# A change to a kernel

A Trainium2 kernel in Tile. Each change is traced through the code before it is run; then its result is given, and at the end why.

## The inputs

From the reference program:

~~~python
D_MODEL = 2048
BATCH = 1
SEQ = 256
DEPTH = 2
GRID_W = 64
CTX_LEN = 256
MIX_WIDTH = D_MODEL
RET_WIDTH = D_MODEL // 4
RET_HEAD_DIM = 128
RET_HEADS = RET_WIDTH // RET_HEAD_DIM
RET_CHUNK = 128
RET_GN_EPS = 1e-5
MLA_WIDTH = D_MODEL // 2
MLA_V = 128
MLA_HEADS = MLA_WIDTH // MLA_V
MLA_NOPE = 128
MLA_ROPE = 64
Q_LORA = D_MODEL // 4
KV_LORA = D_MODEL // 8
ATTN_BLOCK = 128
ROPE_BASE = 10000.0
MLA_SCALE = (MLA_NOPE + MLA_ROPE) ** -0.5
RWKV_WIDTH = D_MODEL // 4
RWKV_HEAD = 64
RWKV_HEADS = RWKV_WIDTH // RWKV_HEAD
RWKV_LORA = 64
RWKV_FEAT = 3 * RWKV_WIDTH + 4 * RWKV_LORA
RWKV_GN_EPS = 64e-5
IN_WIDTHS = (RET_WIDTH, RET_WIDTH, RET_WIDTH, RET_WIDTH,
             Q_LORA, KV_LORA, MLA_ROPE, MLA_WIDTH,
             RWKV_FEAT, RWKV_WIDTH)
N_IN = sum(IN_WIDTHS)
ALPHA = (2 * DEPTH) ** 0.25
OUT_INIT = (8 * DEPTH) ** -0.25
LN_EPS = 1e-5
RMS_EPS = 1e-6
F32 = jnp.float32
kernel_name = 'hybrid_ret_mla_rwkv7_diffusion_block'
~~~

The reference program's inputs, by name, type and shape:

~~~text
x: float32 [1, 256, 2048]
c: float32 [1, 2048]
ctx: float32 [1, 256, 2048]
c_ctx: float32 [2048]
w_ada: float32 [2, 2048, 6144]
b_ada: float32 [2, 6144]
w_in: float32 [2, 2048, 6208]
ret_decay_logit: float32 [2, 2, 4]
ret_gn_g: float32 [2, 512]
mla_q_norm_g: float32 [2, 512]
mla_w_uq: float32 [2, 512, 1536]
mla_kv_norm_g: float32 [2, 256]
mla_w_ukv: float32 [2, 256, 2048]
rwkv_shift_mu: float32 [2, 2, 1792]
rwkv_w0: float32 [2, 2, 512]
rwkv_w2: float32 [2, 2, 64, 512]
rwkv_a0: float32 [2, 2, 512]
rwkv_a2: float32 [2, 2, 64, 512]
rwkv_k_k: float32 [2, 512]
rwkv_k_a: float32 [2, 512]
rwkv_r_k: float32 [2, 8, 64]
rwkv_gn_g: float32 [2, 512]
w_out: float32 [2, 2048, 2048]
ln_g: float32 [2, 2048]
ln_b: float32 [2, 2048]
~~~

## The kernel

This version passes the check below. Parts that the changes do not touch are left out, as marked.

~~~python
import math
from contextlib import ExitStack
import numpy as np
import concourse.bass as bass
import concourse.tile as tile
from concourse import mybir
from concourse._compat import with_exitstack
F32 = mybir.dt.float32
BF16 = mybir.dt.bfloat16
F32R = mybir.dt.float32r
AF = mybir.ActivationFunctionType
ALU = mybir.AluOpType
# ... lines 13 to 16 left out
D = 2048
KT = D // 128
T = 512
NCTX = 256
N_IN = 6208
ALPHA = (2 * L) ** 0.25
LN_EPS = 1e-5
RMS_EPS = 1e-6
RET_EPS = 1e-5
RW_EPS = 64e-5
MLA_SCALE = 192 ** -0.5
RET_SCALE = 128 ** -0.5
# ... lines 29 to 42 stand in the diff
SUBE = ((1,), (1,))
GRAN = 3
MOVE = 1
YE = 10
DUTY = 0.9
RES = 5
YA = 4
CUT = 1
APRE = 1
BEFORE = (12, 0)
ADQ = 0.3
NLATE = 3
NADA = 1
# ... lines 56 to 67 left out
for _n, _w in (("idn", 128), ("blk", 128),
               ("rst", 260), ("val", 8), ("mkf", 128), ("mkb", 128)):
# ... lines 70 to 72 left out
def shape_constants():
# ... lines 74 to 77 left out
    put("idn", np.eye(128))
# ... lines 79 to 87 left out
    put("blk", np.where(m[:, None] // 64 == m[None, :] // 64, 0.5, 0.0))
# ... lines 89 to 96 left out
    put("val", np.tile(np.array([[-CDEC / 2, CDEC / 2, RMS_EPS, -0.5, 0, 0, 0, 0]]), (128, 1)))
# ... lines 98 to 104 left out
for _n, _w in (("mu0", 14), ("mu1", 14), ("w0", 8), ("a0", 8), ("kk", 4), ("ka", 4), ("rk", 4), ("rgn", 4),
# ... lines 106 to 122 left out
def hybrid_kernel(ctx, tc, I, out, dbg=None, layers=L):
# ... lines 124 to 126 left out
    TT = nc.vector.tensor_tensor
    TS = nc.vector.tensor_scalar
    STT = nc.vector.scalar_tensor_tensor
    mm = nc.tensor.matmul
    def copy_a(o, i):
        act(out=o, in_=i, func=AF.Copy)
# ... lines 133 to 136 left out
    wp = ctx.enter_context(tc.tile_pool(name="w", bufs=3))
    stp = ctx.enter_context(tc.tile_pool(name="stg", bufs=NSTG))
# ... lines 139 to 142 left out
    def pbank(shape, name="sm"):
        return psm.tile(shape, F32, tag="sm", name=name)
    cst = cp.tile([128, CST["mkf"][0]], F32, name="cst")
    masks = cp.tile([128, 2, 128], BF16, name="masks")
    def K(name, n=128):
        o, e = CST[name]
        return cst[:n, o:e]
    idn = K("idn")
    def val(i):
        o, _ = CST["val"]
        return cst[:, o + i:o + i + 1]
# ... lines 154 to 160 left out
    with tc.tile_pool(name="ini", bufs=1) as ip:
# ... lines 162 to 166 left out
        act(out=cth, in_=ct, func=AF.Tanh, scale=0.5)
        STT(out=cth, in0=cth, scalar=1.0, in1=ct, op0=ALU.add, op1=ALU.mult)
        nc.vector.memset(scv[:, KT:], 0.0)
        nc.vector.tensor_scalar_mul(out=scv[:, :KT].rearrange("p k a -> p a k"), in0=cth, scalar1=0.5)
        for l in range(layers):
# ... lines 172 to 176 left out
            TS(out=p[:, o + 16:o + 32], in0=p[:, o + 16:o + 32], scalar1=1.0, scalar2=None, op0=ALU.add)
            TT(out=d[:, 0:14], in0=pr("mu0"), in1=pr("mu1"), op=ALU.add)
            TS(out=d[:, 0:14], in0=d[:, 0:14], scalar1=-1.0, scalar2=1.0, op0=ALU.mult, op1=ALU.add)
            TS(out=d[:, 14:30], in0=p[:, PR["w0"][0]:PR["a0"][1]], scalar1=0.5, scalar2=None, op0=ALU.mult)
            TS(out=d[:, 30:34], in0=pr("ka"), scalar1=0.5, scalar2=None, op0=ALU.mult)
            TS(out=d[:, 34:38], in0=pr("ka"), scalar1=-0.5, scalar2=1.0, op0=ALU.mult, op1=ALU.add)
            TS(out=d[:, 38:42], in0=pr("rgn"), scalar1=0.5, scalar2=None, op0=ALU.mult)
            TS(out=d[:, 42:46], in0=pr("retgn"), scalar1=0.5, scalar2=None, op0=ALU.mult)
    def prc(l, name, i):
        o, _ = PR[name]
        return prT[l][:, o + i:o + i + 1]
# ... lines 188 to 207 left out
    loaded, ready = {}, {}
# ... lines 209 to 212 left out
    def ahead(i, store, which, n, make):
        c = 0
        for j in range(i, min(len(pieces), i + 40)):
            if (pieces[j][1] is not None) == which:
                if j not in store:
                    make(j)
                c += 1
                if c == n:
                    return
    def units():
        i = 0
        while True:
            def load(j, tag, bufs):
                src = pieces[j][0]
                loaded[j] = wp.tile([128, src.shape[1], src.shape[2]], F32, tag=tag, name=tag, bufs=bufs)
                dma(out=loaded[j], in_=src)
            def prepare(j):
                ready[j] = pieces[j][1](loaded[j])
            while i >= limit[0] and not looking[0]:
                yield 0.0
# ... lines 233 to 239 stand in the diff
            yield from pieces[i][2](ready[i] if pieces[i][1] else loaded[i])
            i += 1
            pos[0] = i
    def prepare_loaded(load, prepare):
        def f(j):
            if j not in loaded:
                load(j, "raw", NRAW - NHI + 1)
            prepare(j)
        return f
    mainline = units()
    looking = [False]
# ... lines 251 to 253 left out
    def settle(us):
        for d in deferred:
            d[0] -= us
# ... lines 257 to 269 left out
    def M(what):
        credit[0] += FILL[now[0]][what] if isinstance(what, str) else what
        while credit[0] > 0:
            t = next(mainline)
            if t == 0.0:
                settle(credit[0])
                credit[0] = 0.0
                return
            credit[0] -= t
            settle(t)
# ... lines 280 to 286 left out
    def mm3(ps, ah, al, bh, bl, first, last):
        mm(ps, lhsT=ah, rhs=bh, start=first, stop=False)
        mm(ps, lhsT=ah, rhs=bl, start=False, stop=False)
        mm(ps, lhsT=al, rhs=bh, start=False, stop=last)
    def split_act(dst_h, dst_l, src):
        act(out=dst_h, in_=src, func=AF.Copy)
        TT(out=dst_l, in0=src, in1=dst_h.bitcast(F32), op=ALU.subtract)
    def sc(k):
        return scv[:, k:k + 16, :].rearrange("p k a -> p (k a)")
    def ada_part(ps):
        part = stp.tile([128, 512], F32, tag="stg", name="apart")
        copy_a(part[:, :ps.shape[1]], ps)
        return part
    def ada_end(l, f0, ps, part, n=4, which=None):
        for q in which or range(n):
            nc.tensor.transpose(ps[:, 128 * q:128 * q + 128], part[:, 128 * q:128 * q + 128], idn)
# ... lines 303 to 306 left out
        nc.vector.tensor_reduce(out=s4[:, :n], in_=ps[:, :128 * n].rearrange("p (q g u) -> p q u g", g=4, u=32)[:, :, 0:2],
                                axis=AX.X, op=ALU.add)
        TT(out=adaT[l][:, f0:f0 + n, :], in0=s4[:, :n],
           in1=prT[l][:, o:o + n].unsqueeze(2).to_broadcast([128, n, 2]), op=ALU.add)
    def ada_first(l, f0, n, xp):
# ... lines 312 to 315 left out
        for kc in range(0, KT, h):
            raw = xp.tile([128, h, cn], F32, tag="xraw", name="xraw", bufs=4)
            dma(out=raw, in_=wv[:, kc:kc + h, 128 * f0:128 * f0 + cn])
            if APRE:
                M("a0")
            for q in range(h):
                g = (kc + q) % 4
                mm(ps[32 * g:32 * g + 32, :cn], lhsT=sc(kc + q), rhs=raw[:, q], start=(kc + q < 4),
                   stop=(kc + q >= KT - 4))
            if not APRE:
                M("a0")
        part = ada_part(ps[:, :cn])
        M("a1")
        ada_end(l, f0, ps, part, n)
    def ada_pieces(l, b):
        wv = I["w_ada"][l].rearrange("(k p) c -> p k c", p=128)
        st = {}
        def use(raw, k):
# ... lines 334 to 336 left out
            for g in range(4):
                mm(st["ps"][32 * g:32 * g + 32, :], lhsT=sc(k + g), rhs=raw[:, g], start=(k == 0),
# ... lines 339 to 348 left out
    for n, k in (("g", 16), ("cq", 4), ("ckv", 2), ("kr", 1), ("rq", 4), ("rk", 4), ("rv", 4), ("yr", 4), ("ya", 8), ("yw", 4)):
# ... lines 350 to 354 left out
    def group(l, pairs, steps, sub, held=0, part=False):
        wv = I["w_in"][l].rearrange("(k p) c -> p k c", p=128)
        ps, acc = {}, {}
        def use(st, p, k0, cn):
            o = 0
            for i, (w, lat, ev) in enumerate(pairs[p][1]):
                a = NCTX if lat else 0
                keep = p < held or not part
                k1, k2 = (0, KT) if keep else [r for r in steps if r[0] <= k0 < r[1]][0]
                if k0 == k1:
                    shape = [128, T - a]
                    ps[p, i] = pbank(shape, "pmx") if p < held else pm.tile(shape, F32, tag="pm", name="pm")
                for q, (hi, lo) in enumerate(st):
                    k = k0 + q
                    H = state["H", l][k]
                    for n, (x, y) in enumerate(((hi, 0), (hi, 1), (lo, 0))):
                        mm(ps[p, i][:w], lhsT=x[:, o:o + w], rhs=H[y][:, a:], start=(k == k1 and n == 0),
# ... lines 372 to 376 left out
                if k == k2 - 1:
# ... lines 378 to 380 left out
                    elif k1 == 0:
                        acc[p, i] = state["part"].tile([128, T - a], F32, tag=f"ac{p}{i}", name="pacc", bufs=1)
                        copy_a(acc[p, i], b)
                    else:
                        TT(out=acc[p, i], in0=b, in1=acc[p, i], op=ALU.add)
# ... lines 386 to 388 left out
        todo = []
        for k1, k2 in steps:
            for p, (col, tiles) in enumerate(pairs):
                cn = sum(t[0] for t in tiles)
                h = min(k2 - k1, 512 // cn)
                for k0 in range(k1, k2, h):
                    eng = sub(k0 // h)
                    todo.append((wv[:, k0:k0 + h, col:col + cn], lambda raw, eng=eng: split(raw, wp, NHI, eng),
                                 lambda st, p=p, k0=k0, cn=cn: use(st, p, k0, cn)))
        return todo
    def feat_specs(l, hf):
        last = l == L - 1
        specs = []
        for n in range(3):
            def ev(j, n=n):
                return lambda: ev_feat(l, 4 * n + 2 * hf + j, state["ft", l, hf][n][:, j])
            specs.append((C_FEAT + 512 * n + 256 * hf, [(128, last and n == 0, ev(j)) for j in range(2)]))
# ... lines 406 to 408 left out
    def plan():
        for l in range(layers):
# ... lines 411 to 418 left out
            def tiles(name, n, w=128, lat=False, sc_=1.0):
                return [[(w, lat, lambda i=i + q, l=l: ev_scr(name, l, i, scale=sc_, w=w)) for q in range(min(2, n))]
# ... lines 421 to 431 left out
            proj("kv", (C_CKV, tiles("ckv", 2)[0]), (C_KR, tiles("kr", 1, 64)[0]))
# ... lines 433 to 479 left out
    def make_H(l, z, k, sca, sft):
        if isinstance(z, list):
            ps = pm.tile([128, T], F32, tag="pm", name="hT")
            for t in range(4):
                nc.tensor.transpose(ps[:, t * 128:(t + 1) * 128], z[t][:, k * 128:(k + 1) * 128], idn)
# ... lines 485 to 488 left out
        hf = stp.tile([128, T], F32, tag="stg", name="hf")
        for g, sl in ((1, slice(0, NCTX)), (0, slice(NCTX, T))):
            act(out=H[0][:, sl], in_=ps[:, sl], func=AF.Identity, scale=sca[:, k, g:g + 1], bias=sft[:, k, g:g + 1])
            TS(out=hf[:, sl], in0=ps[:, sl], scalar1=sca[:, k, g:g + 1], scalar2=sft[:, k, g:g + 1], op0=ALU.mult,
               op1=ALU.add)
        TT(out=H[1], in0=hf, in1=H[0].bitcast(F32), op=ALU.subtract)
    def ev_scr(name, l, i, lat=False, scale=1.0, w=128):
        def f(ps):
            n = ps.shape[1]
            s = stp.tile([128, T], F32, tag="stg", name="stg")
            act(out=s[:w, :n], in_=ps, func=AF.Copy, scale=scale)
            nc.sync.dma_start(out=scr[name, l][i, :w, T - n:], in_=s[:w, :n])
        return f
    def ev_gate(l, i):
        def f(ps):
# ... lines 504 to 506 left out
            act(out=t[:, :n], in_=ps, func=AF.Tanh, scale=0.5)
            STT(out=s[:, :n], in0=t[:, :n], scalar=1.0, in1=ps, op0=ALU.add, op1=ALU.mult)
            nc.sync.dma_start(out=scr["g", l][i, :, T - n:], in_=s[:, :n])
        return f
    def ev_feat(l, i, dst, tanh=False):
        def f(ps):
            n = ps.shape[1]
            psv = ps.rearrange("p (s t) -> p s t", t=NCTX)
            dv = dst[:, T - n:].rearrange("p (s t) -> p s t", t=NCTX)
            act(out=dv, in_=psv, func=AF.Copy, scale=dpc(l, i))
            e = NCTX - 1
            STT(out=dv[:, :, 1:], in0=psv[:, :, :e], scalar=prc(l, "mu0", i), in1=dv[:, :, 1:], op0=ALU.mult,
                op1=ALU.add)
            STT(out=dv[:, :, :e], in0=psv[:, :, 1:], scalar=prc(l, "mu1", i), in1=dv[:, :, :e], op0=ALU.mult,
                op1=ALU.add)
# ... lines 522 to 524 left out
    def rwkv(rp, l, last):
        twl, al = state["lora", l]
        hs = lambda h: slice(64 * h, 64 * h + 64)
        v4 = lambda ap: ap.rearrange("p (c t) -> p c t", t=64)
        chain = lambda: tc.high_priority(offset=HPO)
        half, Z = {}, [None, None]
        def open_half(hf):
            run_to(f"lora{l}" if hf == 0 else f"fB{l}")
            kF = state["ft", l, hf][1]
            h = half[hf] = dict(kk=rp.tile([128, 2, T], F32, tag="kkF", name="kkF", bufs=1),
                                w2=rp.tile([128, 2, 256], F32, tag="w2t", name="w2t", bufs=1), sq=[])
            for q, src in ((0, "rwkv_w2"), (1, "rwkv_a2")):
# ... lines 537 to 556 stand in the diff
                self.need = not (last and self.seg == 0)
                self.NY = 128 if self.need else 64
                self.s0 = self.seg * NCTX
                self.sg = slice(self.s0, self.s0 + NCTX)
                self.c0 = 2 * self.hf
                self.F = state["ft", l, self.hf]
                self.AR, self.pC, self.bf = {}, {}, {}
        def prepare(S, d, j):
# ... lines 565 to 571 stand in the diff
            hp0 = 64 * d
            cs = slice(j * 128, j * 128 + 128)
# ... lines 574 to 580 stand in the diff
            nc.gpsimd.memset(w[:, :, :, 0], 0.0)
            thv = th[:, 0].rearrange("p (c t) -> p c t", t=64)
            act(out=w[:, 0, :, 1:65], in_=thv, func=AF.Exp, scale=-CDEC / 2, bias=val(0))
            act(out=w[:, 1, :, 1:65], in_=thv, func=AF.Exp, scale=CDEC / 2, bias=val(1))
            for q in range(2):
                wq = w[:, q].rearrange("p c t -> p (c t)")
                nc.vector.tensor_tensor_scan(out=wq, data0=wq, data1=K("rst"), initial=0.0, op0=ALU.mult,
                                             op1=ALU.add)
            Px, Pi, Ri = w[:, 0, :, 0:64], w[:, 0, :, 1:65], w[:, 1, :, 1:65]
            nc.gpsimd.tensor_copy(out=pc[:, j], in_=w[:, 0, :, 64])
            kkv = v4(fwd(h["kk"][:, j, sg]))
            STT(out=ar[:, j, :, 0:64], in0=Px, scalar=-1.0, in1=kkv, op0=ALU.mult, op1=ALU.mult)
            PT = nc.gpsimd.tensor_tensor if RP else TT
            if S.need:
                if d == 0:
                    PT(out=ar[:, j, :, 64:128], in0=Pi, in1=v4(rF[:, j, sg]), op=ALU.mult)
# ... lines 597 to 603 stand in the diff
            STT(out=bf[:, :, 0], in0=bf[:, :, 0], scalar=0.5, in1=Ri, op0=ALU.mult, op1=ALU.mult)
            tn, rn = (ta[:, :, ::-1], Ri[:, :, ::-1]) if d else (ta, Ri)
            kn = v4(kF[:, j, sg])
            TS(out=kx, in0=tn, scalar1=dpc(l, 30 + c), scalar2=dpc(l, 34 + c), op0=ALU.mult, op1=ALU.add)
            TT(out=kx, in0=kx, in1=kn[:, ::-1, :] if d else kn, op=ALU.mult)
            PT(out=kx, in0=kx, in1=rn, op=ALU.mult)
        ORDER = [(d, j) for d in range(2) for j in range(2)]
        def grams(S, d, j):
            ar, bf, mk, NY = S.AR[d], S.bf[d, j], masks[:, d], S.NY
            gps = [pbank([128, 4, 128], "gram") for p in range(2)]
            for i in range(4):
                for p in range(2):
                    hsl = slice(64 * p, 64 * p + 64)
                    mm(gps[p][:, i, :NY], lhsT=bf[hsl, i].rearrange("p a t -> p (a t)"),
                       rhs=ar[hsl, j, i, :NY], start=True, stop=True)
            for p in range(2):
                with chain():
                    TT(out=S.G[:, d, :, 2 * j + p, :NY], in0=gps[p][:, :, :NY],
                       in1=mk[:, :NY].unsqueeze(1).to_broadcast([128, 4, NY]), op=ALU.mult)
            bs = rp.tile([128, 4, 128], F32, tag="bs", name="bs", bufs=1)
            nc.gpsimd.tensor_tensor(out=bs, in0=bf.rearrange("p c a t -> p c (a t)"),
                                    in1=S.pC[d][:, j].unsqueeze(2).to_broadcast([128, 4, 128]), op=ALU.mult)
            return bs
        def token_major(S, d, j, bs):
            tp = pbank([128, 4, 128], "bkT")
            for i in range(4):
                nc.tensor.transpose(tp[:, i], bs[:, i], idn)
            act(out=S.BK[d][:, :, j, :], in_=tp, func=AF.Copy)
        def inverse_blocks(S):
# ... lines 633 to 639 stand in the diff
                        nc.vector.transpose(out=m[bs], in_=Gr[bs, :, 32 * b + 16 * n:32 * b + 16 * n + 16]
                                            .rearrange("p r t -> p t r"))
# ... lines 642 to 650 stand in the diff
                    n = 16 - r0
                    tmp = rp.tile([128, 256], F32, tag="W", name="stmp", bufs=4)
                    h = (s // 2 if s > 1 else 0) if CUT else 0
                    parts = [(h, s), (0, h)] if h else [(0, s)]
                    tvs = [tmp[:, n * a:n * b].rearrange("p (a b) -> p a b", b=b - a) for a, b in parts]
                    for tv, (a, b) in zip(tvs, parts):
                        TT(out=tv, in0=W32[:, r0:, s:s + 1].to_broadcast([128, n, b - a]),
                           in1=Mt[s // 16][:, s % 16:s % 16 + 1, a:b].to_broadcast([128, n, b - a]), op=ALU.mult)
                    for tv, (a, b) in zip(tvs, parts):
                        TT(out=W32[:, r0:, a:b], in0=W32[:, r0:, a:b], in1=tv, op=ALU.add)
                for b in range(2):
                    bs = slice(32 * b, 32 * b + 32)
                    for q in range(2):
                        nc.vector.transpose(out=Gr[bs, :, bs].rearrange("p r t -> p t r")[:, q::2],
                                            in_=W32[64 * q + 32 * b:64 * q + 32 * b + 32])
# ... lines 666 to 672 stand in the diff
            def quadrants(name, product, target):
                ps = [pbank([128, 8, 32], name) for d in range(2)]
                qs = [slice(32 * c, 32 * c + 32) for c in range(4)]
                for k in range(8):
                    for c in range(4):
                        lhs, rhs = product(8 * c + k)
                        mm(ps[c // 2][qs[c], k], lhsT=lhs, rhs=rhs, start=True, stop=True)
                with chain():
                    for n in range(2):
                        copy_a(target(n), ps[0][qs[n]])
                        nc.vector.tensor_copy(out=target(2 + n), in_=ps[1][qs[2 + n]])
                M(name)
            quadrants("pA", lambda r: (Gr[lo, r, hi], TA[r // 16][lo, r % 16]),
                      lambda c: TA[c // 2][hi, 8 * (c % 2):8 * (c % 2) + 8])
            quadrants("pB", lambda r: (TA[r // 16][hi, r % 16], Gr[hi, r, hi]),
                      lambda c: Gr[lo, 8 * c:8 * c + 8, hi])
        def scan(S, hook):
# ... lines 690 to 697 stand in the diff
            uz = [pbank([128, 512], "uz") for d in range(2)]
            W = [None, None]
            def values(d, i):
                flat = vF.rearrange("p j t -> p (j t)")
                for j in range(2):
                    a = T * j + s0 + 64 * (3 - i if d else i)
                    if a:
                        nc.tensor.transpose(uz[d][:, 128 * j:128 * j + 128], flat[:, a - 64:a + 64], idn)
                    else:
                        mm(uz[d][64:128, 128 * j:128 * j + 128], lhsT=flat[:, 0:64], rhs=idn, start=True, stop=True)
                W[d] = rp.tile([128, 256], F32, tag="W", name="W", bufs=4)
                with chain():
                    nc.vector.tensor_copy(out=W[d][64:128], in_=uz[d][64:128, 0:256])
            halves = (slice(0, 64), slice(64, 128)) if need else (slice(0, 64),)
            def from_values(d, i):
                for h in range(4):
                    for r in halves:
                        mm(xy[d][r, hs(h)], lhsT=G[d][64:128, i, h, r], rhs=W[d][64:128, hs(h)],
                           start=(h == 0 and d == 0), stop=(Z[d] is None and h == 3 and d == 1 and r.start == 0))
            def decayed(d, i):
                with chain():
                    nc.gpsimd.tensor_tensor(out=Zc[:, d], in0=Z[d],
                                            in1=pC[d][:, :, i:i + 1].to_broadcast([128, 2, 128]), op=ALU.mult)
# ... lines 721 to 725 left out
            M("zp")
            for d in range(2):
                from_values(d, 0)
            for i in range(4):
                for d in range(2):
                    if Z[d] is not None:
                        for j in range(2):
                            for r in halves:
                                mm(xy[d][r, 128 * j:128 * j + 128], lhsT=AR[d][:, j, i, r], rhs=Z[d][:, j, :],
                                   start=False, stop=(d == 1 and j == 1 and r.start == 0))
                with chain():
                    copy_a(Y[0:64, i % 2::2, :], xyt[0:64])
                hook(f"A{i}")
                M("xy")
                for d in range(2):
                    for h in range(4):
                        mm(uz[d][0:64, hs(h)], lhsT=G[d][0:64, i, h, 0:64], rhs=Y[0:64, 2 * d + i % 2, hs(h)],
                           start=True, stop=True)
                    with chain():
                        copy_a(W[d][0:64], uz[d][0:64, 0:256])
                M("u")
                if not (S.seg == 1 and i == 3):
                    for d in range(2):
                        zp = uz[d][:, 256:384].rearrange("p (j e) -> p j e", j=2)
                        for h in range(4):
                            j, p = divmod(h, 2)
                            mm(zp[hs(p), j], lhsT=BK[d][:, i, j, hs(p)], rhs=W[d][:, hs(h)], start=True, stop=True)
                        Zn = Zb[d][i % 2]
                        with chain():
                            for p in range(2):
                                if Z[d] is None:
                                    nc.vector.tensor_copy(out=Zn[hs(p), :, hs(p)], in_=zp[hs(p)])
                                else:
                                    TT(out=Zn[hs(p), :, hs(p)], in0=Zc[hs(p), d, :, hs(p)], in1=zp[hs(p)], op=ALU.add)
                        Z[d] = Zn
                        if i < 3:
                            decayed(d, i + 1)
                if need:
                    for d in range(2):
                        for h in range(4):
                            mm(xy[d][64:128, hs(h)], lhsT=G[d][0:64, i, h, 64:128], rhs=W[d][0:64, hs(h)], start=False,
# ... lines 767 to 773 stand in the diff
                    for d in range(2):
                        values(d, i + 1)
# ... lines 776 to 784 stand in the diff
            yq = Y[64:128].rearrange("p c (h e) -> p (c h) e", e=64)
            sm = rp.tile([128, 4, 16], F32, tag="gst", name="gst", bufs=1)
            mean, var, rs = sm[64:128, 0], sm[64:128, 1], sm[64:128, 2]
            PT = nc.gpsimd.tensor_tensor if RP else TT
            nc.vector.tensor_reduce(out=mean, in_=yq, axis=AX.X, op=ALU.add)
# ... lines 790 to 796 stand in the diff
            nc.gpsimd.tensor_tensor(out=rs, in0=var, in1=val(3)[64:128].to_broadcast([64, 16]), op=ALU.pow)
            PT(out=yq, in0=yq, in1=rs.unsqueeze(2).to_broadcast([64, 16, 64]), op=ALU.mult)
            S.rkk = stp.tile([128, 2, NCTX], F32, tag="rkk", name="rkk", bufs=1)
            for j in range(2):
                STT(out=S.rkk[:, j], in0=rF[:, j, sg], scalar=prc(l, "rk", S.c0 + j), in1=kF[:, j, sg],
                    op0=ALU.mult, op1=ALU.mult)
        def finish(S):
            vF, Y, sg, rkk, c0 = S.F[2], S.Y, S.sg, S.rkk, S.c0
            yp = pbank([128, 2, 256], "yT")
            for j in range(2):
                for c in range(4):
                    nc.tensor.transpose(yp[:, j, 64 * c:64 * c + 64], Y[64:128, c, 128 * j:128 * j + 128],
                                        idn[64:128, 64:128])
            bp = pbank([128, 2, NCTX], "bp")
            for j in range(2):
                mm(bp[:, j], lhsT=K("blk"), rhs=rkk[:, j], start=True, stop=True)
            TT(out=rkk, in0=vF[:, :, sg], in1=bp, op=ALU.mult)
            for j in range(2):
                STT(out=rkk[:, j], in0=yp[:, j], scalar=dpc(l, 38 + c0 + j), in1=rkk[:, j], op0=ALU.mult,
                    op1=ALU.add)
            nc.sync.dma_start(out=scr["yw", l][c0:c0 + 2, :, sg].rearrange("k p t -> p k t"), in_=rkk)
        Zb = None
# ... lines 819 to 831 stand in the diff
                Zb = [[rp.tile([128, 2, 128], F32, tag=f"Zb{d}{q}", name=f"Zb{d}{q}") for q in range(2)]
                      for d in range(2)]
                for d in range(2):
                    for q in range(2):
                        nc.gpsimd.memset(Zb[d][q], 0.0)
            S.G = rp.tile([128, 2, 4, 4, 128], F32, tag="G", name="G", bufs=1)
            S.BK = [rp.tile([128, 4, 2, 128], F32, tag="BK", name="BK", bufs=2) for d in range(2)]
            copies = []
            for d, j in ORDER:
                bs = grams(S, d, j)
                copies.append(lambda d=d, j=j, bs=bs: token_major(S, d, j, bs))
                M("gram")
# ... lines 844 to 873 stand in the diff
    def reload(mp, name, l, i0, n, tag, lat=False, w=128, bufs=1):
        a = NCTX if lat else 0
        t = mp.tile([128, n, T], F32, tag=tag, name=tag, bufs=bufs)
        nc.sync.dma_start(out=t[:w, :, a:], in_=scr[name, l][i0:i0 + n, :w, a:].rearrange("k p t -> p k t"))
        return t
    def gated_y(mp, l, Y, i, lat):
        a = NCTX if lat else 0
        k = KORDER[i]
        Y[i] = new_H(i, "Y")
        slot = i
        name, i = ("yr", k) if k < 4 else (("ya", k - 4) if k < 12 else ("yw", k - 12))
        yf = reload(mp, name, l, i, 1, "yl", lat, bufs=2)[:, 0, a:]
        g = reload(mp, "g", l, k, 1, "gl", lat, bufs=2)[:, 0, a:]
        TT(out=yf, in0=yf, in1=g, op=ALU.mult)
        split_act(Y[slot][0][:, a:], Y[slot][1][:, a:], yf)
    def mla(mp, l, last):
        a = NCTX if last else 0
# ... lines 891 to 894 left out
        kr = tmp("kr")
        for q in range(2):
            nc.sync.dma_start(out=kr[64 * q:64 * q + 64], in_=scr["kr", l][0, 0:64, :])
        def pair(n, tag):
            return [mp.tile([128, n, T], F32R, tag=tag + p, name=tag + p, bufs=1) for p in ("h", "l")]
        def rope(x):
            lt = x[:, NCTX:]
            sw = pbank([128, NCTX], "sw")
            mm(sw, lhsT=rot[:, 0:128], rhs=lt, start=True, stop=True)
            t = mp.tile([128, NCTX], F32, tag="half", name="ropet", bufs=2)
            TT(out=t, in0=sw, in1=rot[:, 384:640], op=ALU.mult)
            TT(out=lt, in0=lt, in1=rot[:, 128:384], op=ALU.mult)
            TT(out=lt, in0=lt, in1=t, op=ALU.add)
        M("kr")
        rope(kr)
        krh, krl = (mp.tile([128, T], F32R, tag="kr" + p, name="kr" + p, bufs=1) for p in ("h", "l"))
        split_act(krh, krl, kr)
        ones = mp.tile([128, NCTX], F32, tag="half", name="ones", bufs=2)[:, 0:128]
# ... lines 913 to 919 left out
        for name, n, g in (("ckv", 2, "kvn"), ("cq", 4, "qn")):
# ... lines 921 to 925 left out
            ss = pbank([128, T], "rss")
            for i in range(n):
                sq = tmp("sqm")
                act(out=sq[:, b:], in_=xr[i][:, b:], func=AF.Square)
                M("rss")
                mm(ss[:, b:], lhsT=ones, rhs=sq[:, b:], start=(i == 0), stop=(i == n - 1))
            rt = tmp("rt")
            act(out=rt[:, b:], in_=ss[:, b:], func=AF.Sqrt, scale=1.0 / (128 * n), bias=val(2))
            nc.vector.reciprocal(out=rt[:, b:], in_=rt[:, b:])
            hi, lo = nrm[name] = pair(n, name)
            for i in range(n):
                xn = tmp("xn")
                STT(out=xn[:, b:], in0=xr[i][:, b:], scalar=prc(l, g, i), in1=rt[:, b:], op0=ALU.mult, op1=ALU.mult)
                split_act(hi[:, i, b:], lo[:, i, b:], xn[:, b:])
        M("rms")
# ... lines 941 to 943 left out
        def project(h0):
            kn, qn = pair(2, "kn"), pair(2, "qn")
            st = kw.pop(h0)
            for h in range(2):
                ps = pbank([128, T], "pj")
# ... lines 949 to 959 left out
            ps = pbank([128, T], "pj")
            queries(ps, st, 0)
            qr = tmp("qr")
            copy_a(qr[:, a:], ps[:, a:])
            def rotary():
                rope(qr)
                for h in range(2):
                    hs, os = slice(64 * h, 64 * h + 64), slice(64 - 64 * h, 128 - 64 * h)
                    act(out=qrs[h][hs, a:], in_=qr[hs, a:], func=AF.Copy)
                    TT(out=qrs[h][os, a:], in0=qr[hs, a:], in1=qrs[h][hs, a:].bitcast(F32), op=ALU.subtract)
# ... lines 970 to 972 left out
            for h in range(2):
                ps = pbank([128, T], "pj")
# ... lines 975 to 985 left out
            for t in range(0, 4, 2):
                ps = pbank([128, 2, 256], "pj")
                for q in range(2):
                    ts = slice(128 * (t + q), 128 * (t + q) + 128)
                    for k in range(2):
                        mm(ps[:, q], lhsT=kh[:, k, ts], rhs=st[k][0], start=(k == 0), stop=False)
                        mm(ps[:, q], lhsT=kl[:, k, ts], rhs=st[k][0], start=False, stop=False)
                        mm(ps[:, q], lhsT=kh[:, k, ts], rhs=st[k][1], start=False, stop=(k == 1))
# ... lines 994 to 996 left out
        def scores(h, lat, qt):
            kn, qn, qrs, _ = heads[h - h % 2]
            p = h % 2
            nk = T if lat else NCTX
            q0 = NCTX * lat + 128 * qt
            qs = slice(q0, q0 + 128)
            s = pbank([128, nk], "s")
            mm(s, lhsT=qn[0][:, p, qs], rhs=kn[0][:, p, :nk], start=True, stop=False)
            mm(s, lhsT=qn[0][:, p, qs], rhs=kn[1][:, p, :nk], start=False, stop=False)
            mm(s, lhsT=qn[1][:, p, qs], rhs=kn[0][:, p, :nk], start=False, stop=False)
            mm(s, lhsT=qrs[p][:, qs], rhs=krh[:, :nk], start=False, stop=False)
            mm(s, lhsT=qrs[p][:, qs], rhs=krl[:, :nk], start=False, stop=True)
            stt = mp.tile([128, 4], F32, tag="sst", name="sst", bufs=3)
            nc.vector.reduce_max(out=stt[:, 0:1], in_=s, axis=AX.X)
            TS(out=stt[:, 1:2], in0=stt[:, 0:1], scalar1=-MLA_SCALE, scalar2=None, op0=ALU.mult)
            Pm = tmp("Pm")
            act(out=Pm[:, :nk], in_=s, func=AF.Exp, scale=MLA_SCALE, bias=stt[:, 1:2], accum_out=stt[:, 2:3])
            nc.vector.reciprocal(out=stt[:, 3:4], in_=stt[:, 2:3])
            TS(out=Pm[:, :nk], in0=Pm[:, :nk], scalar1=stt[:, 3:4], scalar2=0.5, op0=ALU.mult, op1=ALU.mult)
            return Pm
        for _ in project(0):
            M("pj")
        for h0 in range(0, 8, 2):
            nextp = project(h0 + 2) if h0 < 6 else iter(())
            def idle(n, what):
                for _ in range(n):
                    next(nextp, None)
                M(what)
            blocks = [(h0 + h, lat) for lat in ((1,) if last else (1, 0)) for h in range(2)]
            nxt = [scores(*blocks[0], qt) for qt in range(2)]
            M("s0")
            for n, (h, lat) in enumerate(blocks):
                Ps, nxt = nxt, []
                nk = T if lat else NCTX
# ... lines 1031 to 1035 left out
                M("s")
                PT = [mp.tile([128, 4, NCTX], F32R, tag="PT" + p, name="PT" + p, bufs=1) for p in ("h", "l")]
                for kp in range(nk // 256):
                    tp = pbank([128, 2, NCTX], "pT")
                    for k in range(2):
                        for qt in range(2):
                            kk = 2 * kp + k
                            nc.tensor.transpose(tp[:, k, 128 * qt:128 * qt + 128],
                                                Ps[qt][:, 128 * kk:128 * kk + 128], idn)
                    split_act(PT[0][:, 2 * kp:2 * kp + 2, :], PT[1][:, 2 * kp:2 * kp + 2, :], tp)
# ... lines 1046 to 1049 left out
                M("av")
                av = pbank([128, NCTX], "av")
# ... lines 1052 to 1054 left out
                yo = mp.tile([128, NCTX], F32, tag="half", name="yo", bufs=2)
                copy_a(yo, av)
                nc.sync.dma_start(out=scr["ya", l][h, :, NCTX * lat:NCTX * lat + NCTX], in_=yo)
            for _ in nextp:
                M("pj")
        M("end")
    def ret_decay(mp, l):
        lg = mp.tile([128, 8], F32, tag="lg", name="lg", bufs=1)
        nc.sync.dma_start(out=lg, in_=I["ret_decay_logit"][l].rearrange("d h -> (d h)").unsqueeze(0)
                            .to_broadcast([128, 8]))
        e, q, z2, s = (mp.tile([128, 8], F32, tag=f"lg{i}", name=f"lg{i}", bufs=1) for i in range(4))
        TS(out=e, in0=lg, scalar1=-1.0, scalar2=None, op0=ALU.mult)
        TT(out=e, in0=e, in1=lg, op=ALU.min)
        act(out=e, in_=e, func=AF.Exp)
        TS(out=q, in0=e, scalar1=2.0, scalar2=None, op0=ALU.add)
        nc.vector.reciprocal(out=q, in_=q)
        TT(out=q, in0=q, in1=e, op=ALU.mult)
        TT(out=z2, in0=q, in1=q, op=ALU.mult)
        nc.vector.memset(s, 1.0 / 19)
        for n in (17, 15, 13, 11, 9, 7, 5, 3, 1):
            TT(out=s, in0=s, in1=z2, op=ALU.mult)
            TS(out=s, in0=s, scalar1=1.0 / n, scalar2=None, op0=ALU.add)
        TT(out=s, in0=s, in1=q, op=ALU.mult)
        TS(out=q, in0=lg, scalar1=0.0, scalar2=None, op0=ALU.min)
        STT(out=lg, in0=s, scalar=-2.0, in1=q, op0=ALU.mult, op1=ALU.add)
        return lg
    def retention(mp, l, last):
        a = NCTX if last else 0
# ... lines 1083 to 1087 left out
        def head(h):
            E = mp.tile([128, 2, 640], F32, tag="E", name="E", bufs=1 if last else 2)
            for d in range(2):
                act(out=E[:, d], in_=dst[:, d], func=AF.Exp, scale=lg[:, 4 * d + h:4 * d + h + 1])
            nc.vector.tensor_tensor(out=E, in0=E, in1=dst[:, 2:4], op=ALU.mult)
            Dm = mp.tile([128, 2, T], F32, tag="Dm", name="Dm", bufs=2)
            for j in range(2):
                o = 128 * j
                TT(out=Dm[:, j, 0:256], in0=E[:, 0, 128 - o:384 - o], in1=E[:, 1, 384 - o:640 - o], op=ALU.add)
                TT(out=Dm[:, j, 256:512], in0=E[:, 0, 384 - o:640 - o], in1=E[:, 1, 128 - o:384 - o], op=ALU.add)
# ... lines 1098 to 1101 left out
            vp = pbank([128, 4, 128], "rvT")
            for t in range(4):
                nc.tensor.transpose(vp[:, t], vf[:, 128 * t:128 * t + 128], idn)
            v = mp.tile([128, 4, 128], F32, tag="rvt", name="rvt", bufs=2)
            copy_a(v, vp)
            SD = mp.tile([128, 2, T], F32, tag="SD", name="SD", bufs=2)
            SL = mp.tile([128, 2, NCTX], F32, tag="SL", name="SL", bufs=2)
            for j in range(2):
                s = pbank([128, T], "rs")
                mm(s[:, a:], lhsT=k[:, 128 * j:128 * j + 128], rhs=q[:, a:], start=True, stop=True)
                TT(out=SD[:, j, a:], in0=s[:, a:], in1=Dm[:, j, a:], op=ALU.mult)
# ... lines 1113 to 1158 left out
    def out_proj(zp, l, last):
        Y, z, own = {}, {}, {}
# ... lines 1161 to 1174 left out
        def use(st, cb, i):
# ... lines 1176 to 1204 left out
            if cb == 3 and i >= KT - NLATE:
# ... lines 1206 to 1208 left out
                todo = late
            else:
                todo = [(i, st[0])]
# ... lines 1212 to 1282 left out
        k = fp.tile([128, 2, T], F32, tag="kF", name="kF")
# ... lines 1284 to 1293 left out
    def layer(l, fpc, fp):
        now[0] = l
        last = l == L - 1
        with tc.tile_pool(name=f"rw{l}", bufs=1) as rp:
# ... lines 1298 to 1305 left out
        with tc.tile_pool(name=f"ml{l}", bufs=1) as mp:
            mla(mp, l, last)
        run_to(f"ret{l}")
        if last:
            with tc.tile_pool(name=f"z{l}", bufs=1) as zp:
# ... lines 1311 to 1315 left out
                with tc.tile_pool(name=f"re{l}", bufs=1) as mp:
# ... lines 1317 to 1321 left out
                with tc.tile_pool(name="fin", bufs=1) as fin:
# ... lines 1323 to 1336 left out
        with tc.tile_pool(name=f"re{l}", bufs=1) as mp:
# ... lines 1338 to 1340 left out
        with tc.tile_pool(name=f"z{l}", bufs=1) as zp:
# ... lines 1342 to 1377 left out
    with tc.tile_pool(name="xin", bufs=1) as xp:
# ... lines 1379 to 1411 left out
~~~

## The check

Each version is built for the chip and then run in the instruction-level simulator with its race detector on. The run must end, and the outputs must be finite and agree with the reference within bounds. A version can fail by a data race, a semaphore race, a deadlock, NaN or inf, wrong values, a read of memory that it has not written, or a refusal by the build. The simulator fills memory that was never written with NaN and refuses most reads of bytes that still belong to an earlier tile. Tile gives a tile its slot at its first write; tiles of one tag take their slots in the order in which the code first writes them, while other ready work may be reordered; a deadlock over slots is found when the kernel is built.

## Change 1, to the kernel above

~~~diff
--- before.py
+++ after.py
@@ -29,14 +29,14 @@
 CDEC = math.exp(-0.5)
 FILL = [
     dict(zq=0.7, end0=17.28, a0=3.38, a1=0.7, ada=2.41, begin=3.59, sq=2.6, nr=8.0, z0=5.0,
-         gram=0.7, tp=0.4, inv0=0.07, inv1=29.0, pA=1.2, pB=1.2, xy=0.6, u=0.5, zp=0.5,
+         gram=0.7, tp=0.4, inv0=0.7, inv1=14.0, inv2=15.0, pA=1.2, pB=1.2, xy=0.6, u=0.5, zp=0.5,
          kr=8.65, rss=3.69, rms=7.04, pj=1.74, rope=3.02, s0=5.05, s=0.47, av=1.41, s1=1.5, end=5.5, ret0=0.85,
          ret=2.09),
     dict(zq=0.2, end0=15.71, ada=6.79, begin=9.04, sq=1.32, nr=8.31, z0=5.0, gram=0.5, tp=0.3,
-         inv0=0.7, inv1=27.0, pA=1.2, pB=1.2, xy=0.68, u=0.45, zp=0.55, kr=9.24, rss=1.71, rms=3.8,
+         inv0=0.7, inv1=14.0, inv2=13.0, pA=1.2, pB=1.2, xy=0.68, u=0.45, zp=0.55, kr=9.24, rss=1.71, rms=3.8,
          pj=0.14, rope=2.75, s0=3.42, s=0.0, av=0.0, s1=0.49, end=0.82, ret0=0.45, ret=1.57),
 ]
-NRAW = 7
+NRAW = 9
 HPO = 300
 RP = True
 NHI = 4
@@ -233,7 +233,7 @@
             if i not in held:
                 ahead(i, ready, True, NHI, prepare_loaded(load, prepare))
             ahead(i, loaded, True, NRAW, lambda j: load(j, "raw", NRAW - NHI + 1))
-            ahead(i, loaded, False, NADA, lambda j: load(j, "raw2", 1))
+            ahead(i, loaded, False, NADA, lambda j: load(j, "raw2", NADA + 1))
             looking[0] = False
             while i >= limit[0]:
                 yield 0.0
@@ -537,20 +537,27 @@
                 nc.sync.dma_start(out=h["w2"][:, q, :],
                                   in_=I[src][l].rearrange("d r c -> (d r) c")[:, 256 * hf:256 * hf + 256])
             for j in range(2):
-                sq = rp.tile([128, T], F32, tag="tb", name="sq", bufs=4)
+                sq = rp.tile([128, T], F32, tag="tb", name="sq", bufs=6)
                 act(out=sq, in_=kF[:, j], func=AF.Square, scale=prc(l, "kk", 2 * hf + j))
                 h["sq"].append(sq)
-        def unit_keys(hf):
+        def key_norms(hf):
+            h = half[hf]
+            ss = pbank([128, 2, 4, 2], "ss")
+            for j in range(2):
+                for t in range(4):
+                    mm(ss[:, j, t], lhsT=h["sq"][j][:, 128 * t:128 * t + 128], rhs=K("blk")[:, 0:128:64], start=True,
+                       stop=True)
+            h["rn"] = rp.tile([128, 2, 4, 2], F32, tag="rn", name="rn", bufs=1)
+            TS(out=h["rn"], in0=ss, scalar1=2.0, scalar2=1e-24, op0=ALU.mult, op1=ALU.max)
+            nc.gpsimd.tensor_tensor(out=h["rn"], in0=h["rn"], in1=val(3).to_broadcast([128, 16]), op=ALU.pow)
+        def unit_keys(hf, j):
             kF, h = state["ft", l, hf][1], half[hf]
-            for j in range(2):
-                ss = pbank([128, T], "ss")
-                mm(ss, lhsT=K("blk"), rhs=h["sq"][j], start=True, stop=True)
-                nr = rp.tile([128, T], F32, tag="tb", name="nr", bufs=4)
-                act(out=nr, in_=ss, func=AF.Sqrt, scale=2.0)
-                TS(out=nr, in0=nr, scalar1=1e-12, scalar2=None, op0=ALU.max)
-                nc.vector.reciprocal(out=nr, in_=nr)
-                STT(out=h["kk"][:, j], in0=kF[:, j], scalar=prc(l, "kk", 2 * hf + j), in1=nr, op0=ALU.mult,
-                    op1=ALU.mult)
+            nr = pbank([128, T], "nr")
+            for t in range(4):
+                nc.tensor.transpose(nr[:, 128 * t:128 * t + 128],
+                                    h["rn"][:, j, t].unsqueeze(2).to_broadcast([128, 2, 64]), idn)
+            STT(out=h["kk"][:, j], in0=kF[:, j], scalar=prc(l, "kk", 2 * hf + j), in1=nr, op0=ALU.mult,
+                op1=ALU.mult)
         class Segment:
             def __init__(self, n):
                 self.n, (self.hf, self.seg) = n, divmod(n, 2)
@@ -565,7 +572,7 @@
             rF, kF, vF = S.F
             h = half[S.hf]
             if d not in S.AR:
-                S.AR[d] = rp.tile([128, 2, 4, 128], F32, tag="AR", name="AR", bufs=4)
+                S.AR[d] = rp.tile([128, 2, 4, 128], F32, tag="AR", name="AR", bufs=3)
                 S.pC[d] = rp.tile([128, 2, 4], F32, tag="pC", name="pC", bufs=4)
             ar, pc, sg, c = S.AR[d], S.pC[d], S.sg, S.c0 + j
             fwd = (lambda ap: ap[:, ::-1]) if d else (lambda ap: ap)
@@ -574,7 +581,7 @@
             z = pbank([128, 2, NCTX], "z")
             mm(z[:, 0], lhsT=h["w2"][hp0:hp0 + 64, 0, cs], rhs=twl[hp0:hp0 + 64, sg], start=True, stop=True)
             mm(z[:, 1], lhsT=h["w2"][hp0:hp0 + 64, 1, cs], rhs=al[hp0:hp0 + 64, sg], start=True, stop=True)
-            th = rp.tile([128, 2, NCTX], F32, tag="tb", name="th", bufs=4)
+            th = rp.tile([128, 2, NCTX], F32, tag="tb", name="th", bufs=6)
             act(out=fwd(th[:, 0]), in_=z[:, 0], func=AF.Tanh, scale=0.5, bias=dpc(l, 14 + 4 * d + c))
             act(out=fwd(th[:, 1]), in_=z[:, 1], func=AF.Tanh, scale=0.5, bias=dpc(l, 22 + 4 * d + c))
             w = rp.tile([128, 2, 4, 65], F32, tag="w", name="w", bufs=2)
@@ -597,7 +604,7 @@
                 else:
                     rr = v4(rF[:, j, sg])[:, ::-1, :]
                     PT(out=ar[:, j, :, 64:128], in0=Pi[:, :, ::-1], in1=rr, op=ALU.mult)
-            bf = S.bf[d, j] = rp.tile([128, 4, 2, 64], F32, tag="bf", name="bf", bufs=4)
+            bf = S.bf[d, j] = rp.tile([128, 4, 2, 64], F32, tag="tb", name="bf", bufs=6)
             ta = v4(th[:, 1])
             kx = bf[:, :, 1]
             STT(out=bf[:, :, 0], in0=ta, scalar=1.0, in1=kkv, op0=ALU.add, op1=ALU.mult)
@@ -633,7 +640,7 @@
             Gr = S.G.rearrange("p d i h c -> p (d i h) c")
             Mt = {}
             for n in (1, 0):
-                m = rp.tile([128, 16, 32], F32, tag="tb", name="Mt", bufs=4)
+                m = rp.tile([128, 16, 32], F32, tag="tb", name="Mt", bufs=6)
                 for b in range(2):
                     bs = slice(32 * b, 32 * b + 32)
                     with chain():
@@ -642,9 +649,10 @@
                         copy_a(m[64 + 32 * b:96 + 32 * b], m[bs])
                 Mt[n] = m
             W32 = rp.tile([128, 16, 32], F32, tag="bs", name="S", bufs=1)
-            nc.gpsimd.memset(W32, 0.0)
-            for q in range(2):
-                nc.gpsimd.memset(W32[64 * q:64 * q + 64].rearrange("p a b -> p (a b)")[:, q:512:34], 1.0)
+            with chain():
+                nc.gpsimd.memset(W32, 0.0)
+                for q in range(2):
+                    nc.gpsimd.memset(W32[64 * q:64 * q + 64].rearrange("p a b -> p (a b)")[:, q:512:34], 1.0)
             with chain():
                 for s in range(31, 0, -1):
                     r0 = s // 2
@@ -666,7 +674,7 @@
         def inverse_rest(S):
             Gr = S.G.rearrange("p d i h c -> p (d i h) c")
             lo, hi = slice(0, 32), slice(32, 64)
-            TA = [rp.tile([128, 16, 32], F32, tag="tb", name="TA", bufs=4) for d in range(2)]
+            TA = [rp.tile([128, 16, 32], F32, tag="tb", name="TA", bufs=6) for d in range(2)]
             for d in range(2):
                 with chain():
                     nc.vector.transpose(out=TA[d][lo], in_=Gr[lo, 16 * d:16 * d + 16, lo])
@@ -690,8 +698,7 @@
             rF, kF, vF = S.F
             s0, need, AR, BK, pC = S.s0, S.need, S.AR, S.BK, S.pC
             G = [S.G[:, d] for d in range(2)]
-            Y = S.Y = rp.tile([128, 4, 256], F32, tag="Y", name="Y", bufs=2)
-            Yb = [rp.tile([128, 2, 256], F32, tag="tb", name="Yb", bufs=4) for n in range(2)] if need else None
+            Y = S.Y = rp.tile([128, 4, 256], F32, tag="Y", name="Y", bufs=1)
             Zc = rp.tile([128, 2, 2, 128], F32, tag="bs", name="Zc", bufs=1)
             xyt = pbank([128, 2, 256], "xy")
             xy = [xyt[:, d] for d in range(2)]
@@ -767,7 +774,10 @@
                                stop=(d == 1 and h == 3))
                     for d in range(2):
                         c = 3 - i if d else i
-                        copy_a(Yb[c // 2][64:128, c % 2] if d else Y[64:128, c], xy[d][64:128])
+                        if i < 2:
+                            copy_a(Y[64:128, c], xy[d][64:128])
+                        else:
+                            TT(out=Y[64:128, c], in0=Y[64:128, c], in1=xy[d][64:128], op=ALU.add)
                 if i < 3:
                     hook(f"B{i}")
                     M("zq")
@@ -776,9 +786,6 @@
                     M("zp")
                     for d in range(2):
                         from_values(d, i + 1)
-            if need:
-                for n in range(2):
-                    TT(out=Y[64:128, 2 * n:2 * n + 2], in0=Y[64:128, 2 * n:2 * n + 2], in1=Yb[n][64:128], op=ALU.add)
         def norm(S):
             rF, kF, vF = S.F
             Y, sg = S.Y, S.sg
@@ -790,7 +797,7 @@
             TS(out=mean, in0=mean, scalar1=1.0 / 64, scalar2=None, op0=ALU.mult)
             PT(out=yq, in0=yq, in1=mean.unsqueeze(2).to_broadcast([64, 16, 64]), op=ALU.subtract)
             for n in range(0, 16, 8):
-                y2 = rp.tile([128, 8, 64], F32, tag="tb", name="y2", bufs=4)
+                y2 = rp.tile([128, 8, 64], F32, tag="tb", name="y2", bufs=6)
                 act(out=y2[64:128], in_=yq[:, n:n + 8], func=AF.Square)
                 nc.vector.tensor_reduce(out=var[:, n:n + 8], in_=y2[64:128], axis=AX.X, op=ALU.add)
             TS(out=var, in0=var, scalar1=1.0 / 64, scalar2=RW_EPS, op0=ALU.mult, op1=ALU.add)
@@ -819,13 +826,14 @@
         M("begin")
         open_half(0)
         M("sq")
-        unit_keys(0)
+        key_norms(0)
         M("nr")
-        S = Segment(0)
+        for j in range(2):
+            unit_keys(0, j)
+        S, before = Segment(0), None
         for d, j in ORDER:
             prepare(S, d, j)
             M("z0")
-        before, normed = None, None
         for n in range(4):
             if S.seg == 0:
                 Z[:] = [None, None]
@@ -844,30 +852,30 @@
                 if len(copies) > 1:
                     copies.pop(0)()
                 M("tp")
+            if before:
+                norm(before)
             inverse_blocks(S)
             M("inv0")
             copies.pop()()
-            if normed:
-                finish(normed)
-                normed = None
             M("inv1")
+            if before:
+                finish(before)
+            M("inv2")
             inverse_rest(S)
             N, todo = Segment(n + 1) if n < 3 else None, {}
             if N:
                 us = [lambda d=d, j=j: prepare(N, d, j) for d, j in ORDER]
                 if N.seg:
-                    todo = dict(zip(("A0", "B0", "B1", "B2"), us))
+                    todo = dict(zip(("A0", "A1", "A2", "B2"), us))
                 else:
-                    todo = dict(zip(("A1", "B1", "A2", "B2"), us))
+                    todo = dict(zip(("B1", "A2", "B2", "A3"), us))
                     todo["S"] = lambda: open_half(N.hf)
-                    todo["A0"] = lambda: unit_keys(N.hf)
-            if before:
-                todo["A3"] = lambda: norm(before)
+                    todo["A0"] = lambda: key_norms(N.hf)
+                    todo["B0"] = lambda: unit_keys(N.hf, 0)
+                    todo["A1"] = lambda: unit_keys(N.hf, 1)
             scan(S, lambda at: todo[at]() if at in todo else None)
-            normed, before = before, S if S.need else None
+            before = S if S.need else None
             S = N
-        if normed:
-            finish(normed)
         norm(before)
         M("end0")
         finish(before)
~~~

### Trace

1. Hunks in order.
- `FILL`: `inv0`, `inv1` altered, new key `inv2` in both dicts. `NRAW` 7 to 9, so tag `raw` has 6 slots instead of 4.
- `raw2` goes from 1 to `NADA + 1` = 2 slots.
- Tag `tb` goes from 4 to 6 slots. `unit_keys` is split into `key_norms` (PSUM `ss` [128,2,4,2], new tile `rn`) and a per-j `unit_keys` (PSUM `nr`).
- `AR` has 3 slots instead of 4. `bf` moves from its own tag (4 slots) into `tb`.
- The `W32` memsets move under `chain()`.
- `Yb` is removed, `Y` has 1 slot instead of 2, and output halves are added in place for `i >= 2`.
- The main loop places `norm(before)` and `finish(before)` around `inverse_blocks`. The hooks are remapped and `normed` is gone.

2. `M(what)` looks up `FILL[now[0]][what]`. The new `M("inv2")` finds 15.0 for layer 0 and 13.0 for layer 1. `nr` and `z0` remain. No key is missing.

3. Weight slots. `ahead(i, loaded, True, NRAW, ...)` keeps 9 pieces loaded, of which `NHI` = 4 are already prepared by `split`. Five raw tiles are pending, plus one in turnover, against 6 slots. Formerly it was 3 plus 1 against 4. For `raw2` one piece is ahead and one may be in use, against 2 slots. Outside the `held` pieces, nothing needs more tiles than slots.

4. Space. In `rp`: `bf` frees 4 x 2 KiB, `AR` 4 KiB and `Y` 4 KiB. `tb` adds 2 x 2 KiB and `rn` adds 64 bytes. The net is about -12 KiB. In `wp`: `raw` is at most 512 columns x 4 B = 2 KiB, so +4 KiB. `raw2` holds four 512-column rows, 8 KiB, so +8 KiB. The RWKV phase is level to within 64 bytes. The MLA, retention and `z` phases gain 12 KiB. Their totals cannot be formed, since many allocation lines are left out. This stays a residual risk.

5. `key_norms` values. `lhsT=h["sq"][j][:, 128t:...]` is [128 features, 128 tokens]. `K("blk")[:, 0:128:64]` picks columns 0 and 64, each 0.5 on its own head's features. So `ss[token, j, t, head]` is half the sum of squares. `scalar1=2.0`, then max 1e-24, then power `val(3)` = -0.5 gives 1/max(norm, 1e-12), the old value. Eight matmuls with `start=True` share one bank. The PSUM page of the Trainium skill says `first_mm` clears bits and not data, and none of these accumulates, so all eight results survive.

6. Operands in `key_norms`. `TS` reads PSUM on VectorE. The gpsimd power reads only `rn` and `cst`, both SBUF, and GpSimd runs the same op in `norm`. Its output is [128,2,4,2] while `in1` is `to_broadcast([128, 16])`. Is that refused? Both have 16 elements per partition in the same order, so the values pair correctly. Whether the builder demands equal shapes is not shown by a printed line. This is a second residual risk.

7. `unit_keys`. The transpose input `rn[:, j, t].unsqueeze(2).to_broadcast([128,2,64])` has 128 elements with step 0 inside a head. `nr[f, 128t + token]` becomes `rn[token, j, t, f // 64]`, which is right for head f // 64. The output is one fp32 bank of 512 columns, written in full by four transposes. The `STT` takes `kF` from SBUF and only `nr` from PSUM, so the one-PSUM-input rule holds. The transpose input is three-dimensional, again without a printed check.

8. Order of keys against users. Startup runs `key_norms(0)`, both `unit_keys`, then four `prepare`. For the second half the hook order is S, A0, B0, A1, B1, A2, B2, A3: `open_half`, norms, keys 0, keys 1, prepares (0,0), (0,1), (1,0), (1,1). Each `kk[:, j]` is written before its read. The old `kkF` was last read by prepares in the scan of segment 0, so its single slot is free.

9. `tb` slots. Startup: sq, sq, then th, bf four times. After the norms the sq tiles are released. At the fourth prepare bf0 to bf2 are live, plus th3 and bf3, which makes 5 of 6. Slots come from a free pool, so bf0 need not be the one reused. `grams` ends the bf tiles. Then come two `y2`, two `Mt` and two `TA`, each pair dying before the scan needs more. The two `TA` end with `pB`, before the scan, and in the scan the next four bf and passing th fit. In a half change, sq, sq are released at A0 before the first th at B1. There is no cycle.

10. `AR` with 3 slots. During the scan of S both of its tiles are live until the `i = 3` matmuls `lhsT=AR[d][:, j, i, r]`. N.AR[0] takes slot three. N.AR[1] is first written in `prepare(N, 1, 0)`, at A2 for N.seg = 1 and at B2 otherwise, both before `i = 3` in the code. Does this deadlock? The blocked write waits for the `i = 3` matmuls. Those need `Z`, `G`, `xyt` and `W`, and none of these depends on N's `AR`. The blocked prepare holds one `w` tile and the later prepare uses the other of 2. Its `z` bank is released after the two Tanh reads, before `ar`. Its `bf` chain needs `th`, `kk` and `Ri`, not `ar`. Other ready work may go ahead, so the wait ends. `W32` has the same form: it waits for the last `bs`, which is read by `copies.pop()()` further down.

11. `W32` memsets under priority. The tag `bs` is still first written in code order, after the fourth `bs`. Priority cannot lift it past the slot release, and `token_major` does not need `W32`. This closes.

12. `Y` accumulation. i=0 copies d0 into c=0 and d1 into c=3. i=1 copies c=1 and c=2. i=2 adds d0 to c=2 and d1 to c=1. i=3 adds c=3 and c=0. Every add follows a copy of the same c. The TT has `Y` in SBUF and `xy` in PSUM, both at partition 64. Partitions 0 to 63 belong to `Y[0:64, i % 2::2, :]` and do not overlap. Dependencies on the `xy` bank are tracked, so the next `from_values` waits for the adds.

13. `Y` with 1 slot. Scan n=1 writes `Y` first at `xyt[0:64]`, after `finish(before)` in code order. `finish` reads the old `Y` and needs nothing of the new one. `rkk`, one slot, is stored by `finish` before the next `norm`. In the last layer n=0 and n=2 give `before = None`, and both guards skip. After n=3 `norm(before)` and `finish(before)` handle segment 3. All needed segments are stored once.

14. `norm` and `finish` now read the features earlier than before, so no feature tile has to live longer. PSUM in `finish` is two banks, with no scan banks held at that point in code order.

15. Weighing. No certain fault was found. The riskiest new access is the early write of N's second `AR` tile with three slots. It is closed because the `i = 3` matmuls, `lhsT=AR[d][:, j, i, r]`, do not depend on N's `AR`. What remains is a build refusal, from the [128,16] operand against a four-dimensional output or from space in the later phases. The forecast is that the version passes.

Verdict before the run: it passes the check (chance of passing: 69 in 100).

### Result

The version was refused by the build.

~~~text
AssertionError: matmul: the stationary operand (lhsT) lowers to [[16, 128], [1, 2], [0, 64]], which must be a [K, M] pattern with exactly one free dimension (got 3 dims including the partition dim); slice or rearrange lhsT so its free dims merge (the compiler back end: "RHS AP can only have one free dimension")
  line 1399, in hybrid_kernel: st = layer(l, *st)
  line 1310, in layer: rwkv(rp, l, last)
  line 832, in rwkv: unit_keys(0, j)
  line 557, in unit_keys: nc.tensor.transpose(nr[:, 128 * t:128 * t + 128],
~~~

## Trying a fix

Step 7 of the trace noted that the transpose input is three-dimensional without a printed check; this is that check. In the message, 16 is the row length of `rn`, and [1, 2], [0, 64] are the two heads and their repeat. The steps cannot merge, so this fix gives the repeated values a tile of their own.

~~~diff
--- before.py
+++ after.py
@@ -553,8 +553,10 @@
         def unit_keys(hf, j):
             kF, h = state["ft", l, hf][1], half[hf]
+            rx = rp.tile([128, T], F32, tag="tb", name="rx", bufs=6)
+            nc.vector.tensor_copy(out=rx.rearrange("p (a e) -> p a e", e=64),
+                                  in_=h["rn"][:, j].rearrange("p t a -> p (t a)").unsqueeze(2).to_broadcast([128, 8, 64]))
             nr = pbank([128, T], "nr")
             for t in range(4):
-                nc.tensor.transpose(nr[:, 128 * t:128 * t + 128],
-                                    h["rn"][:, j, t].unsqueeze(2).to_broadcast([128, 2, 64]), idn)
+                nc.tensor.transpose(nr[:, 128 * t:128 * t + 128], rx[:, 128 * t:128 * t + 128], idn)
             STT(out=h["kk"][:, j], in0=kF[:, j], scalar=prc(l, "kk", 2 * hf + j), in1=nr, op0=ALU.mult,
                 op1=ALU.mult)
~~~

Each transpose now reads 128 contiguous columns, one free dimension, with the same values in the same order. `rx` takes a slot of `tb`, 2 KiB as its other tiles, so no space is added. Its four transposes free it and need no later `tb` tile; with both `sq` tiles read, six slots suffice. The build stopped after `key_norms(0)` had been traced, so its operands were accepted there. Space in the later phases and slot order stay untested and carry most of the risk. Chance of passing: 72 in 100.

The patched version passed the check.

The run confirms that a flattened copy in `rx` meets the build's rule and that six `tb` slots and the pool sizes hold; the patched version was not run on a chip. The patch cures the fault for the check. It gives up no part of the change, at the price of one VectorE copy and a passing `tb` tile per `unit_keys` call. The printed code shows no second place to mend. No hunk was tested alone.

## Why change 1 failed

The deciding rule comes from the message: lhsT "must be a [K, M] pattern with exactly one free dimension". Two free dims longer than 1 merge only if the outer step equals the inner step times the inner count; here the repeat inside a head makes that product 0, while the outer step, from head to head, is 1. Before the change the norms were summed by a matmul with `lhsT=K("blk")`, a plain slice, and nothing was transposed there.

On a chip. The build refuses this version, so no program exists and nothing reaches a chip.

The trace in hindsight. Step 7 went wrong. It noted "The transpose input is three-dimensional, again without a printed check" and moved on, having checked only values, bank size and the single PSUM input.

The printed code hinted at the rule. `grams` flattens its stationary operand with `bf[hsl, i].rearrange("p a t -> p (a t)")`, and `sc` does so with `"p k a -> p (k a)"`. Working out the steps would have shown that no such flattening exists for the broadcast view.

Step 15 then dropped this doubt from its residual risks. It named only the [128, 16] operand of step 6 and space. The patched version keeps that `ALU.pow` line and those pool sizes and passes, so neither was a fault in the build. The step 4 recount holds: about -12 KiB in `rp`, +12 KiB in `wp`.

To carry over. When a change feeds a broadcast or sliced view to a matmul or transpose as the stationary operand, write out its [step, count] pairs. Confirm that the free dims merge into one, because a repeat inside a longer stepped dim does not.
